# A change to a kernel

A Trainium2 kernel in Tile. Each change is traced through the code before it is run; then its result is given, and at the end why.

## The inputs

From the reference program:

~~~python
D_MODEL = 1024
BATCH = 1
SEQ = 512
DEPTH = 2
DEC_BATCH = 8
DEC_SEQ = 4
PAST_LEN = 4096
PAGE_SIZE = 128
N_MIXERS = 2
N_CONV_LAYERS = (DEPTH + 1) // 2
N_RET_LAYERS = DEPTH // 2
CONV_WIDTH = 3
N_HEADS = 4
QK_DIM = D_MODEL
HEAD_DK = QK_DIM // N_HEADS
V_DIM = 2 * D_MODEL
HEAD_DV = V_DIM // N_HEADS
RET_IN = 2 * QK_DIM + 2 * V_DIM
CHUNK = 128
D_FF = -(-8 * D_MODEL // (3 * 256)) * 256
RMS_EPS = 1e-6
GN_EPS = 1e-6
ROPE_BASE = 10000.0
kernel_name = "hybrid_shortconv_retention_decode_step"
_drawn_inputs = setup_inputs
def setup_inputs(seed: int = 0) -> dict:
    key = jax.random.key(seed)
    ks = jax.random.split(key, 16)
    nrm = jax.random.normal
    D = D_MODEL
    return {
        "x_prompt": nrm(ks[0], (BATCH, SEQ, D), jnp.float32),
        "x_sample": nrm(ks[1], (DEC_BATCH, DEC_SEQ, D), jnp.float32),
        "state_conv": nrm(ks[2], (N_CONV_LAYERS, DEC_BATCH, CONV_WIDTH - 1, D), jnp.float32),
        "state_ret": 0.5 * nrm(ks[3], (N_RET_LAYERS, DEC_BATCH, N_HEADS, HEAD_DK, HEAD_DV), jnp.float32),
        "norm_mix": 1.0 + 0.02 * nrm(ks[4], (DEPTH, D), jnp.float32),
        "norm_ffn": 1.0 + 0.02 * nrm(ks[5], (DEPTH, D), jnp.float32),
        "conv_w_in": nrm(ks[6], (N_CONV_LAYERS, D, 3 * D), jnp.float32) * D ** -0.5,
        "conv_w": nrm(ks[7], (N_CONV_LAYERS, CONV_WIDTH, D), jnp.float32) * CONV_WIDTH ** -0.5,
        "conv_w_out": nrm(ks[8], (N_CONV_LAYERS, D, D), jnp.float32) * D ** -0.5,
        "ret_w_in": nrm(ks[9], (N_RET_LAYERS, D, RET_IN), jnp.float32) * D ** -0.5,
        "ret_gn": 1.0 + 0.02 * nrm(ks[10], (N_RET_LAYERS, V_DIM), jnp.float32),
        "ret_w_out": nrm(ks[11], (N_RET_LAYERS, V_DIM, D), jnp.float32) * V_DIM ** -0.5,
        "ffn_w_gate": nrm(ks[12], (DEPTH, D, D_FF), jnp.float32) * D ** -0.5,
        "ffn_w_up": nrm(ks[13], (DEPTH, D, D_FF), jnp.float32) * D ** -0.5,
        "ffn_w_down": nrm(ks[14], (DEPTH, D_FF, D), jnp.float32) * D_FF ** -0.5,
        "final_norm": 1.0 + 0.02 * nrm(ks[15], (D,), jnp.float32),
    }
def setup_inputs(seed=0):
    import zlib
    import numpy as np
    out = dict(_drawn_inputs(seed))
    spreads = {}
    factors = {'norm_ffn': 3.157, 'ret_gn': 7.439, 'final_norm': 2.848}
    for name, (base, spread) in spreads.items():
        noise = np.random.default_rng([zlib.crc32(name.encode()), seed]).standard_normal(out[name].shape)
        drawn = base * np.exp(spread * noise) if base else spread * noise
        out[name] = __import__('jax').numpy.asarray(drawn.astype(out[name].dtype))
    for name, factor in factors.items():
        out[name] = (out[name] * factor).astype(out[name].dtype)
    return out
~~~

## The kernel

This version passes the check below. Parts that the changes do not touch are left out, as marked.

~~~python
from contextlib import ExitStack
import concourse.bass as bass
import concourse.tile as tile
from concourse import mybir
from concourse._compat import with_exitstack
F32 = mybir.dt.float32
F32R = mybir.dt.float32r
AF = mybir.ActivationFunctionType
ALU = mybir.AluOpType
P = 128
D = 1024
KT = D // P
SEQ = 512
NB = 8
DS = 4
NS = NB * DS
T = SEQ + NS
HT = T // 2
NH = 4
DV = 512
# ... lines 21 to 23 left out
KP = KT // 2
# ... lines 25 to 29 left out
LATE = 3
# ... lines 31 to 38 left out
def hybrid_decode_kernel(ctx: ExitStack, tc: tile.TileContext, a: dict, o: dict):
    nc = tc.nc
    const = ctx.enter_context(tc.tile_pool(name="const", bufs=1))
    resid = ctx.enter_context(tc.tile_pool(name="resid", bufs=1))
    wts = ctx.enter_context(tc.tile_pool(name="wts", bufs=3))
    uid = [0]
    def nm(s):
        uid[0] += 1
        return f"{s}_{uid[0]}"
    ps = ctx.enter_context(tc.tile_pool(name="ps", bufs=2, space=bass.MemoryType.PSUM))
    kinds, at = ["m"], [0]
    def wide(kind):
        kinds[0], at[0] = kind, 0
    def psum():
        kind = kinds[0][at[0] % len(kinds[0])]
        at[0] += 1
        if kind == "s":
            return [bank(), bank()]
        return ps.tile([P, 2, 512], F32, tag="mm", name=nm("mm"), bufs=2)
    def bank():
        return ps.tile([P, 512], F32, tag="sm", name=nm("sm"), bufs=4)
    def half(pt, hf):
        return pt[hf] if isinstance(pt, list) else pt[:, hf, :]
    def each(fn, pt, *aps):
        if isinstance(pt, list):
            for hf in range(2):
                fn(pt[hf][:, :HT], *[ap[:, hf, :] for ap in aps])
        else:
            fn(pt[:, :, :HT], *aps)
# ... lines 68 to 74 left out
    ones = const.tile([P, P], F32, tag="ones", name="ones")
    nc.vector.memset(ones, 1.0)
# ... lines 77 to 88 left out
    x = [resid.tile([P, T], F32, tag=f"x{k}", name=f"x{k}") for k in range(KT)]
    xh = [resid.tile([P, T], F32R, tag=f"xh{k}", name=f"xh{k}") for k in range(KT)]
    xl = [resid.tile([P, T], F32R, tag=f"xl{k}", name=f"xl{k}") for k in range(KT)]
    sqacc = resid.tile([P, T], F32, tag="sqacc", name="sqacc")
    sqlast = resid.tile([P, T], F32, tag="sqlast", name="sqlast")
    R = resid.tile([P, 2, HT], F32, tag="R", name="R")
# ... lines 95 to 98 left out
    def load_piece(src, n, parts=False, sw=None, keep=None, adding=False):
        if sw is None:
            w = wts.tile([P, n], F32, tag="w", name=nm("w"))
            wh, wl = parts2(n)
        else:
            w = sw.tile([P, n], F32, tag="w2", name=nm("w2"))
            wh, wl = parts2(n, sw, ("h2", "l2"))
        def load(c=slice(0, n), queue=nc.sync):
            last_load[0] = queue.dma_start(w[:, c], src[:, c])
        def parted(c=slice(0, n)):
            if adding:
                return split_adding(wh, wl, w, src)
            return split(wh[:, c], wl[:, c], w[:, c])
        if keep is not None:
            keep.append(w)
        if parts:
            return wh, wl, load, parted
        load()
        parted()
        return wh, wl
    last_product = [None]
    def mm3(out, lh, ll, rh, rl, start, stop):
        nc.tensor.matmul(out, lh, rh, start=start, stop=False, skip_group_check=True)
        nc.tensor.matmul(out, lh, rl, start=False, stop=False, skip_group_check=True)
        last_product[0] = nc.tensor.matmul(out, ll, rh, start=False, stop=stop, skip_group_check=True)
    def project(pt, wh, wl, off, ah, al, first=True, last=True, ks=None, hfs=(0, 1), weave=iter(())):
        ks = list(ks or range(len(ah)))
        for k in ks:
            c = slice(off + k * P, off + (k + 1) * P)
            for i, (w, act) in enumerate(((wh, ah), (wh, al), (wl, ah))):
                for hf in hfs:
                    last_product[0] = nc.tensor.matmul(
                        half(pt, hf)[:, :HT],
                        w[:, c],
                        act[k][:, hf * HT : (hf + 1) * HT],
                        start=(first and k == ks[0] and i == 0),
                        stop=(last and k == ks[-1] and i == 2),
                    )
            next(weave, None)
# ... lines 138 to 140 left out
    def split(dh, dl, src):
        h = nc.scalar.activation(dh, src, AF.Copy)
        last_low[0] = nc.vector.tensor_sub(dl, src, dh.bitcast(F32))
        return h
    def split_adding(dh, dl, w, src):
        nc.scalar.activation(dh, w, AF.Copy)
        nc.scalar.activation(dl, dh.bitcast(F32), AF.Copy, scale=-1.0)
        nc.gpsimd.dma_start(dl, src, accum_op=ALU.add)
    def split_x(kt, gain, c=slice(0, T)):
        h = nc.scalar.activation(xh[kt][:, c], x[kt][:, c], AF.Copy, scale=gain)
# ... lines 151 to 155 left out
    def square_sum(kt, pool, tag="sq", bufs=2, c=slice(0, T), first=0, last=KT - 1, add=None):
# ... lines 157 to 161 left out
        else:
            sq = pool.tile([P, T], F32, tag=tag, name=nm("sq"), bufs=bufs) if pool else sqlast
# ... lines 164 to 172 left out
    def rms_scale(sample=False, pt=None, rest=4):
        n = 6 if sample else 5
        pt = pt or psum()
        ms = half(pt, 0)[:, 496:502]
        cols = [slice(tt * P, (tt + 1) * P) for tt in range(4)] + [slice(T - P, T), slice(SEQ, T)]
        for tt in range(n):
            lhs = sqacc[:, cols[tt]]
            if tt == 5:
                lhs = sqlast[:, :P]
                nc.vector.tensor_copy(
                    lhs.rearrange("p (g c) -> p g c", c=NS),
                    sqacc[:, SEQ:].unsqueeze(1).to_broadcast([P, P // NS, NS]),
# ... lines 185 to 189 left out
        for _ in range(rest):
            yield
        for tt, hf, at, lo, hi in (
            (0, 0, 0, 0, P), (1, 0, P, 0, P), (2, 0, 2 * P, 0, HT - 2 * P),
            (2, 1, 0, HT - 2 * P, P), (3, 1, 3 * P - HT, 0, P), (4, 1, SEQ - HT, P - NS, P),
        ):
            spread(half(pt, hf)[:, at : at + hi - lo], tt, lo, hi)
        each(lambda p, r: nc.scalar.activation(r, p, AF.Copy), pt, R)
# ... lines 198 to 201 left out
    def residual(kt, pt):
        def add(p, xk):
            last_residual[0] = nc.vector.tensor_add(xk, xk, p)
        each(add, pt, halves(x[kt]))
    wide("mmss")
    with ExitStack() as c0:
        low = c0.enter_context(tc.tile_pool(name="cv0", bufs=1, reuse_waits="tile"))
        one = c0.enter_context(tc.tile_pool(name="cv1", bufs=1, reuse_waits="tile"))
        tp = c0.enter_context(tc.tile_pool(name="cv", bufs=2, reuse_waits="tile"))
        high = c0.enter_context(tc.tile_pool(name="cv2", bufs=1, side="right", reuse_waits="tile"))
        fs = one.tile([P, KT, NB, 6], F32, tag="fs", name="fs")
        cs = one.tile([P, KT, 18], F32, tag="cs", name="cs")
        R2 = one.tile([P, 2, HT], F32, tag="R2", name="R2")
        st = one.tile([P, KT, NB, 2], F32, tag="st", name="st")
        yhh = low.tile([P, KT, T], F32R, tag="yh", name="yh")
        yll = high.tile([P, KT, T], F32R, tag="yl", name="yl")
        yh, yl = [[t[:, k, :] for k in range(KT)] for t in (yhh, yll)]
        def start():
            pieces = [load_piece(a["cvin"][j], KT * P, parts=True) for j in range(3)]
            parts = [slice(0, P), slice(P, KP * P), slice(KP * P, KT * P)]
            nc.sync.dma_start(x[0], a["xT"][0])
            nc.scalar.dma_start(vec, a["vec"])
            pieces[0][2](parts[0])
            pieces[1][2](parts[0], nc.scalar)
            queued = last_load[0]
# ... lines 227 to 233 stand in the diff
            steps = [lambda c=slice(hf * HT, (hf + 1) * HT): split_x(0, g_mix(0, 0), c) for hf in range(2)]
            steps[1:1] = [lambda: pieces[0][3](parts[0])]
            steps += [lambda p=p: p[3](parts[0]) for p in pieces[1:]]
            for kt in range(1, KT):
                steps.append(lambda kt=kt: split_x(kt, g_mix(0, kt)))
                nc.sync.dma_start(x[kt], a["xT"][kt])
                if kt in (1, 3):
                    for p in pieces:
                        p[2](parts[1 + kt // 3])
                        steps.append(lambda p=p, kt=kt: p[3](parts[1 + kt // 3]))
# ... lines 244 to 253 left out
            pts = [psum() for _ in range(3)]
            for kt in range(KT):
                for p, pt in zip(pieces, pts):
                    project(pt, p[0], p[1], 0, xh, xl, kt == 0, kt == KT - 1, ks=[kt])
            return pts
        def products(f, weave=iter(())):
            pts = []
            for j in range(3):
                wh, wl = load_piece(a["cvin"][3 * f + j], KT * P)
                pt = psum()
                project(pt, wh, wl, 0, xh, xl, weave=weave)
                pts.append(pt)
            return pts
        def scaled(f, pts, raw=None):
            out = []
            for i, r in enumerate((R, R2)):
                d = raw[i] if raw else tp.tile([P, 2, HT], F32, tag=f"bc{i}", name=nm("bc"))
                if raw:
                    nc.vector.tensor_mul(d, d, r)
                else:
                    each(lambda p, di, ri: nc.vector.tensor_mul(di, p, ri), pts[i], d, r)
                out.append(d)
            return out
        def mix(f, pts, raw=None):
            bR, cR = scaled(f, pts, raw)
            ph = pts[2]
            u = tp.tile([P, 2 + T], F32, tag="u", name=nm("u"))
            nc.gpsimd.memset(u[:, 0:2], 0.0)
            each(lambda p, ui, ci: nc.vector.tensor_mul(ui, ci, p), ph, halves(u[:, 2:]), cR)
            nc.gpsimd.tensor_copy(
                fs[:, f, :, 2:6], u[:, 2 + SEQ :].rearrange("p (b s) -> p b s", b=NB)
            )
            y = tp.tile([P, T], F32, tag="y", name=nm("y"))
            ys = y[:, SEQ:].rearrange("p (b s) -> p b s", b=NB)
            nc.scalar.activation(y[:, :SEQ], u[:, 0:SEQ], AF.Copy, scale=w_cv(0, f))
            nc.vector.tensor_scalar_mul(ys, fs[:, f, :, 0:4], w_cv(0, f))
            for j in (1, 2):
                nc.vector.scalar_tensor_tensor(
                    y[:, :SEQ], u[:, j : j + SEQ], w_cv(j, f), y[:, :SEQ], op0=ALU.mult, op1=ALU.add
# ... lines 293 to 296 left out
            nc.gpsimd.tensor_copy(cs[:, f, 0:2], u[:, SEQ : SEQ + 2])
# ... lines 298 to 300 left out
            by = tp.tile([P, T], F32, tag="by", name=nm("by"))
            nc.vector.tensor_mul(by, y, bR.rearrange("p a b -> p (a b)"))
            split(yh[f], yl[f], by)
        steps = rms_scale()
        pts = [start()]
        raw = []
        for i in range(2):
            d = tp.tile([P, 2, HT], F32, tag=f"bc{i}", name=nm("bc"))
            each(lambda p, di: nc.scalar.activation(di, p, AF.Copy), pts[0][i], d)
            raw.append(d)
        pts.append(products(1, steps))
        nc.vector.tensor_mul(R2, R, R)
        mix(0, pts[0], raw)
        mix(1, pts[1])
# ... lines 315 to 318 left out
        for n in PAIRED[0]:
            wh, wl = load_piece(a["cvout"][n], KT * P)
            pt = psum()
            project(pt, wh, wl, 0, yh, yl)
            residual(n, pt)
# ... lines 324 to 332 left out
    def mixed(wh, wl, w, src):
        n = KP * P
        nc.scalar.activation(wh, w, AF.Copy)
        nc.vector.tensor_sub(wl[:, :n], w[:, :n], wh[:, :n].bitcast(F32))
        nc.scalar.activation(wl[:, n:], wh[:, n:].bitcast(F32), AF.Copy, scale=-1.0)
        nc.gpsimd.dma_start(wl[:, n:], src[:, n:], accum_op=ALU.add)
    def weights7(src1, src2, sw):
# ... lines 340 to 353 left out
        p2 = parts2(2 * n, sw, ("h2", "l2"))
        split(*p2, w2)
        p3 = parts2(2 * n)
        mixed(*p3, w3, src2)
        p4 = parts2(n, sw, ("h4", "l4"))
        split(*p4, w4)
        def part(p, at):
            return [t[:, at * n : (at + 1) * n] for t in p]
        return {
            1: part(p1, 0), 2: part(p1, 1), 6: part(p2, 0), 5: part(p2, 1),
            7: part(p3, 0), 4: part(p3, 1), 3: part(p4, 0),
        }
    OPERAND = {1: 0, 5: 1, 2: 2, 3: 3, 7: 4, 6: 5, 4: 6}
    class Job:
# ... lines 368 to 373 left out
        def product(self, out, which, first):
            wh, wl = self.w[which]
            at, n = OPERAND[which], len(self.oh)
            for k in range(n):
                c = slice(k * P, (k + 1) * P)
                for i, (w, b) in enumerate(((wh, self.oh), (wh, self.ol), (wl, self.oh))):
                    last = nc.tensor.matmul(
                        out, w[:, c], b[k][:, at, :],
# ... lines 382 to 384 left out
                if which not in (5, 6, 2):
                    with tc.issue_after(last.ins):
                        next(self.weave, None)
        def begin(self):
            self.a = bank()[:, :HT]
            self.product(self.a, 1, True)
            self.take("u1", self.a)
        def middle(self):
            for which in (5, 6) if self.lead else (6, 5):
                if which == 6:
                    self.product(self.a, 6, False)
                    self.take("u2", self.a)
                else:
                    self.c = bank()[:, :HT]
# ... lines 399 to 425 left out
    def summed(dst, finish):
        def take(what, src):
            d = dst()
            at = {"1": d[:, 0, :HT], "2": d[:, 0, HT:], "3": d[:, 1, HT:]}
# ... lines 430 to 436 left out
    def ffn(layer, next_gain):
        with ExitStack() as c1:
            tp = c1.enter_context(tc.tile_pool(name=f"ff{layer}", bufs=4, reuse_waits="tile"))
            sw = c1.enter_context(tc.tile_pool(name=f"sw{layer}", bufs=1, reuse_waits="tile"))
            fp = c1.enter_context(tc.tile_pool(name=f"ffp{layer}", bufs=2, reuse_waits="tile"))
            one = c1.enter_context(tc.tile_pool(name=f"ffo{layer}", bufs=1, reuse_waits="tile"))
            lp = c1.enter_context(tc.tile_pool(name=f"ffl{layer}", bufs=1, reuse_waits="tile"))
# ... lines 444 to 458 left out
            def operand(kt):
# ... lines 460 to 464 left out
                nc.scalar.activation(where, halves(x[kt]), AF.Copy, scale=g_ffn(layer, kt))
                return (operands_left if kt < KP else operands_rest)(f, oh[k], ol[k])
            def gate_up(m):
                made = {}
                def tile2(tag):
                    if tag not in made:
                        made[tag] = tp.tile([P, 2, T], F32, tag="gu", name=nm(tag))
                    return made[tag]
                def gate(what, src):
                    g = tile2("g")
                    r = R.rearrange("p a b -> p (a b)").unsqueeze(1).to_broadcast([P, 2, T])
                    if what == "c21":
                        nc.scalar.activation(g[:, 1, :HT], src, AF.Copy)
                    elif what == "c12":
                        nc.vector.tensor_mul(g, g, r)
                        nc.scalar.activation(g, g, AF.Silu)
                        nc.vector.tensor_mul(g, g, r)
                def up(what, src):
                    g, u = tile2("g"), tile2("u")
                    if what == "c21":
                        nc.vector.tensor_mul(u[:, 1, :HT], src, g[:, 1, :HT])
                    elif what == "c22":
                        nc.vector.tensor_mul(u[:, 1, HT:], u[:, 1, HT:], g[:, 1, HT:])
# ... lines 488 to 500 left out
            def group_weights(n, ms, spare=False):
                c = slice(ms[0] * P, (ms[-1] + 1) * P)
# ... lines 503 to 508 left out
            def down(ms, order):
# ... lines 510 to 514 left out
                for n in order[:lead]:
                    ahead[n] = group_weights(n, ms), psum()
                    project(ahead[n][1], *ahead[n][0], 0, ah, al, last=False, ks=older)
                for n in order:
                    if n in ahead:
                        (wh, wl), pt = ahead[n]
                        project(pt, wh, wl, 0, ah, al, first=False, ks=(g - 1, 2 * g - 1))
                    else:
                        wh, wl = group_weights(n, ms, ms[-1] < HJ - 1 and n % 2 == 1)
                        pt = psum()
                        project(pt, wh, wl, 0, ah, al)
                    residual(n, pt)
                    if ms[-1] == HJ - 1:
                        if next_gain is not None and n % KP not in held:
                            split_x(n, next_gain(n))
                        square_sum(n, tp, "gu", 4, first=order[0], last=made_in[-1])
                if next_gain is not None and ms[-1] == HJ - 1:
                    for n in order:
# ... lines 533 to 537 left out
            for kt in PAIRED[layer]:
                made = operand(kt)
                with ExitStack() as held:
                    if kt == KT - 1:
                        held.enter_context(tc.issue_after(made.ins))
                        held.enter_context(tc.issue_after(last_low[0].ins))
# ... lines 544 to 550 left out
            steps = rms_scale(rest=9)
# ... lines 552 to 559 left out
    def final(ms, acts, group_weights, fp, tp):
        ah, al = acts
        ws = [group_weights(n, ms) for n in range(KT - LATE, KT)]
        sums = {}
        def products(hf):
            c = slice(hf * HT, (hf + 1) * HT)
            for n in range(KT - LATE, KT):
                wh, wl = ws[n - KT + LATE]
                pt = [None, None]
                pt[hf] = bank()
                project(pt, wh, wl, 0, ah, al, hfs=(hf,))
                nc.vector.tensor_add(x[n][:, c], x[n][:, c], half(pt, hf)[:, :HT])
                square_sum(n, tp, "gu", 4, c=c, add=nc.vector)
                yield
        def gained(hf):
            c = slice(hf * HT, (hf + 1) * HT)
            y = [fp.tile([P, 4, HT], F32, tag="f", name=nm("ya")), tp.tile([P, 4, HT], F32, tag="gu", name=nm("yb"))]
            for kt in range(KT):
                with tc.issue_after(last_square[0].ins) if hf and kt == KT - 2 else ExitStack():
                    nc.scalar.activation(y[kt // 4][:, kt % 4, :], x[kt][:, c], AF.Copy, scale=g_fin(kt))
            return y
        def scale(hf):
            pt = bank()
            mq = pt[:, 496:499]
            for i, at in enumerate((0, P, HT - P)):
                cols = slice(hf * HT + at, hf * HT + at + P)
# ... lines 586 to 589 left out
            for i, (lo, hi) in enumerate(((0, P), (0, P), (3 * P - HT, P))):
                last_spread[0] = spread(pt[:, i * P : i * P + hi - lo], i, lo, hi)
            sums[hf] = pt[:, :HT]
        def out(hf, y, w):
            yy = y[w // 2][:, w % 2 * 2 : w % 2 * 2 + 2, :]
            if w == 0:
                with tc.issue_after(last_square[0].ins):
                    nc.scalar.activation(R[:, hf, :], sums[hf], AF.Copy)
                for i in range(2):
                    nc.gpsimd.tensor_tensor(yy[:, i, :], yy[:, i, :], R[:, hf, :], op=ALU.mult)
            else:
                nc.vector.tensor_mul(yy, yy, sums[hf].unsqueeze(1).to_broadcast([P, 2, HT]))
# ... lines 602 to 604 left out
        def idle(n, ins):
            with tc.issue_after(ins):
                wm = bank()
                for _ in range(n):
                    last_spread[0] = nc.tensor.matmul(wm[:, :P], ones, ones, start=True, stop=True)
# ... lines 610 to 619 left out
        rest = scale(1)
        with tc.issue_after(last_spread[0].ins):
            next(rest)
        idle(5, last_sum[1].ins)
        y1 = gained(1)
        out(0, y0, 2)
        out(0, y0, 3)
        drain(rest)
        for w in range(4):
            out(1, y1, w)
    ffn(0, lambda kt: g_mix(1, kt))
# ... lines 631 to 636 stand in the diff
        qm = one.tile([P, 2, 4, 2, 8], F32, tag="qm", name="qm")
        scp = one.tile([P, P], F32R, tag="scp", name="scp")
        nc.gpsimd.memset(scp.bitcast(F32), 0.0)
        nc.gpsimd.memset(qm, 0.0)
        places = one.tile([NS, 4, P], F32R, tag="places", name="places")
        with tc.issue_after(last_residual[0].ins):
            nc.vector.tensor_copy(places, cb[:NS, 800 : 800 + 4 * P].rearrange("p (w c) -> p w c", w=4))
        sum4 = one.tile([P, NS], F32R, tag="sum4", name="sum4")
        part4 = one.tile([P, 2, NS], F32, tag="part4", name="part4")
        for i in range(2):
            nc.vector.tensor_add(
                part4[:, i, :], ident[:, 2 * i * NS : (2 * i + 1) * NS], ident[:, (2 * i + 1) * NS : (2 * i + 2) * NS]
            )
        nc.vector.tensor_add(sum4, part4[:, 0, :], part4[:, 1, :])
        xs = one.tile([P, KT, NS], F32, tag="xs", name="xs")
        for kt in range(KT):
            nc.vector.tensor_scalar_mul(xs[:, kt, :], x[kt][:, SEQ:], g_mix(1, kt))
        def grouped(t):
            return t.rearrange("p (g c) -> p g c", g=4)
        def placed(out, hi, lo, w):
            nc.tensor.matmul(out, places[:, 2 * w, :], hi, start=True, stop=False)
            nc.tensor.matmul(out, places[:, 2 * w + 1, :], lo, start=False, stop=True)
        cos, sin = sqacc, sqlast
        def token_tiles(tt):
# ... lines 661 to 671 stand in the diff
            steps = rms_scale(True, [bank(), bank()])
            ws = [load_piece(a["rtqk"][0, 2 + dt], KT * P) for dt in range(2)]
            pts = [psum() for _ in ws]
            for part in (MADE[:KP], MADE[KP:]):
                for (wh, wl), pt in zip(ws, pts):
                    first = part[0] == MADE[0]
                    project(pt, wh, wl, 0, xh, xl, first, not first, ks=part, weave=iter(()) if first else steps)
            qw, qpt = load_piece(a["rtqk"][0, 0], KT * P), [bank(), bank()]
            project(qpt, *qw, 0, xh, xl, weave=steps)
            drain(steps)
            for i, t in enumerate((cos, sin)):
                nc.sync.dma_start(t, a["rope"][i])
            for which in (1, 0):
                qk_scale(st, which)
                for dt in range(2 if which else 1):
                    qk_rotate(st, which, dt, pts[dt] if which else qpt)
        def qk_scale(st, which):
            gi = halves(st["gt"][:, which, :])
            nc.vector.tensor_mul(gi, gi, R)
        def qk_project(h, st, which, dt, inside=None):
            wh, wl = load_piece(a["rtqk"][h, which * 2 + dt], KT * P)
            pt = [bank(), bank()] if inside else psum()
            if inside:
                project(pt, wh, wl, 0, xh, xl, last=False, ks=range(KP))
                inside()
                project(pt, wh, wl, 0, xh, xl, first=False, ks=range(KP, KT))
            else:
                project(pt, wh, wl, 0, xh, xl)
            qk_rotate(st, which, dt, pt)
        def qk_rotate(st, which, dt, pt):
            r = st["rot"][which]
            each(
                lambda p, ri, gi: nc.vector.tensor_mul(ri, p, gi), pt, halves(r[:, dt, :]), halves(st["gt"][:, which, :])
            )
# ... lines 706 to 712 stand in the diff
            nc.vector.tensor_mul(r[:, 1, :], r[:, 1, :], cos)
            nc.vector.tensor_sub(r[:, 0, :], r[:, 0, :], t0)
# ... lines 715 to 722 stand in the diff
            pv = [bank() for _ in range(4)]
            pvs = psum()
            raw = []
            for c in range(4):
                wh, wl = load_piece(a["rtv"][h, c], 2 * DV, keep=raw)
                for k2 in range(2):
                    kt = 2 * c + k2
                    cw = slice(k2 * DV, (k2 + 1) * DV)
                    for tt in range(4):
# ... lines 732 to 735 left out
                if c % 2:
                    for g in range(4):
                        kt = 2 * c - 2 + g
                        nc.tensor.matmul(
                            pvs[g * NS : (g + 1) * NS, 0, :], xs[:, kt, :],
                            raw[kt // 2][:, kt % 2 * DV : (kt % 2 + 1) * DV],
                            start=(c == 1), stop=(c == 3), skip_group_check=True,
                        )
                if c == 1:
                    qk_split(h, st, 1)
                    qk_split(h, st, 0)
                    sample_scores(h, st)
                    for dt in range(2):
                        qsrc = st["rot"][0][:, dt, SEQ:].rearrange("p (g r s) -> p g r s", g=4, r=2)
                        for r in range(2):
                            nc.vector.tensor_scalar_mul(
# ... lines 752 to 765 stand in the diff
            for tt in range(4):
                nc.scalar.activation(vh[:, tt, :], pv[tt], AF.Copy, scale=rN[:, tt : tt + 1])
                nc.vector.scalar_tensor_tensor(
                    vl[:, tt, :], pv[tt], rN[:, tt : tt + 1], vh[:, tt, :].bitcast(F32),
                    op0=ALU.mult, op1=ALU.subtract,
                )
            st["v"] = (vh, vl, v2)
        def keys(h, st):
            krot = st["rot"][1]
            pt = psum()
# ... lines 776 to 784 left out
            pt = psum()
            for dt in range(2):
                nc.tensor.transpose(pt[:NS, 0, token_tiles(dt)], krot[:, dt, SEQ:], ident)
            k2 = tp.tile([NS, 2, 2 * P], F32R, tag="vs", name=nm("k2"), bufs=1)
            split(k2[:, 0, :], k2[:, 1, :], pt[:NS, 0, : 2 * P])
            st["kn"] = (knh, knl, k2)
        def state(h, st, c):
            knh, knl, k2 = st["kn"]
            vh, vl, v2 = st["v"]
            if c == 0:
                st["state"] = [bank(), bank()]
                st["mid"] = [
                    tp.tile([P, 2, DV], F32R, tag=t, name=nm("mid"), bufs=1) for t in ("rot0", "mid")
                ]
            for dt, pt in enumerate(st["state"]):
                for jt in (2 * c, 2 * c + 1):
                    at = slice((jt % 2) * 256 + dt * P, (jt % 2) * 256 + (dt + 1) * P)
                    mm3(
                        pt, knh[:, jt // 2, at], knl[:, jt // 2, at],
                        vh[:, jt, :], vl[:, jt, :], jt == 0, jt % 2 == 1,
                    )
            for dt, pt in enumerate(st["state"]):
                if c == 0:
                    split(st["mid"][0][:, dt, :], st["mid"][1][:, dt, :], pt)
                else:
                    so = tp.tile([P, DV], F32, tag="yn", name=nm("so"), bufs=2)
                    nc.scalar.activation(so, pt, AF.Copy)
                    nc.sync.dma_start(o["retp"][h, dt], so)
        def sample_operands(h, st):
            k2, v2 = st["kn"][2], st["v"][2]
            pt = psum()
            placed(pt[:, 0, :], *v2, 0)
            placed(pt[:, 1, : 2 * P], k2[:, 0, :], k2[:, 1, :], 1)
            vs = tp.tile([P, DV], F32R, tag="vs", name=nm("vs"), bufs=1)
            nc.scalar.activation(vs, pt[:, 0, :], AF.Copy)
# ... lines 820 to 823 left out
        def gate_project(h, st, n, inside=None):
            if n == 0:
                st["gate"] = tp.tile([P, 4, T], F32, tag="gate", name=nm("gate"), bufs=1)
            wh, wl = load_piece(a["rtg"][h, n], KT * P)
            pt = [bank(), bank()] if inside else psum()
            if inside:
                project(pt, wh, wl, 0, xh, xl, last=False, ks=range(KP))
                inside()
                project(pt, wh, wl, 0, xh, xl, first=False, ks=range(KP, KT))
            else:
                project(pt, wh, wl, 0, xh, xl)
            g = halves(st["gate"][:, n, :])
            each(lambda p, gi, r: nc.vector.tensor_mul(gi, p, r), pt, g, R)
            nc.scalar.activation(g, g, AF.Silu)
            nc.scalar.activation(g, g, AF.Copy, scale=g_ret(h * 4 + n))
        def scores(h, st, c):
# ... lines 840 to 843 left out
            pt = bank()
            cs = slice(c * 256, (c + 1) * 256)
            for i in range(2):
                js = token_tiles(2 * c + i)
                for dt in range(2):
                    mm3(
                        pt[:, i * 256 : (i + 1) * 256], kh[:, dt, js], kl[:, dt, js],
                        qh[:, dt, cs], ql[:, dt, cs], dt == 0, dt == 1,
                    )
            sf = tp.tile([P, 384], F32, tag="rt0", name=nm("sf"), bufs=1)
# ... lines 854 to 867 stand in the diff
            vh, vl, _ = st["v"]
            qh, ql = st["q"]
            mh, ml = st["mid"]
            c = it // 2
            pt = bank()
            ts_ = token_tiles(it)
            for dt in range(2 * c):
                mm3(pt, qh[:, dt, ts_], ql[:, dt, ts_], mh[:, dt, :], ml[:, dt, :], dt == 0, False)
            for jt in range(2 * c, it + 1):
                at = token_tiles((it % 2) if jt % 2 == 0 else 2)
                mm3(
                    pt, st["sh"][:, c, at], st["sl"][:, c, at], vh[:, jt, :], vl[:, jt, :], jt == 0, jt == it,
                )
            return pt
        def gated(h, st, yn, it, pt=None):
            pt = bank() if pt is None else pt
            for n in range(4):
                last_product[0] = nc.tensor.transpose(pt[:, token_tiles(n)], yn[:, token_tiles(n)], ident)
            if it < 4:
                gs = st["gate"][:, :, token_tiles(it)]
                nc.vector.tensor_mul(gs, gs, pt.rearrange("p (n t) -> p n t", n=4))
            else:
                gs = st["gate"][:, :, SEQ:].rearrange("p n (g c) -> p n g c", g=4)
                ys = pt.rearrange("p (n g c) -> p n g c", n=4, g=4)[:, :, :, 0:8]
                nc.vector.tensor_mul(gs, gs, ys)
        def gated_pair(h, st, *pair):
            pt = psum()
            for i, (yn, it) in enumerate(pair):
                gated(h, st, yn, it, pt[:, i, :])
        def sample_scores(h, st):
            qrot, krot = st["rot"]
            pt = psum()
            for dt in range(2):
                nc.tensor.matmul(
                    pt[:NS, 0, :NS], krot[:, dt, SEQ:], qrot[:, dt, SEQ:], start=(dt == 0), stop=(dt == 1)
                )
            ss = tp.tile([NS, NS], F32, tag="ss", name=nm("ss"), bufs=1)
            nc.vector.tensor_mul(ss, pt[:NS, 0, :NS], mask_s[:NS])
            s2 = tp.tile([NS, 2, NS], F32R, tag="s2", name=nm("s2"), bufs=1)
            split(s2[:, 0, :], s2[:, 1, :], ss)
            placed(pt[:, 1, :NS], s2[:, 0, :], s2[:, 1, :], 1)
            nc.scalar.activation(grouped(scp)[:, :, 0:8], grouped(pt[:, 1, :NS]), AF.Copy)
        rets_in = a["rets"].rearrange("(g r) h d p v -> r h d p g v", r=2)
        rets_out = o["rets"].rearrange("(g r) h d p v -> r h d p g v", r=2)
        def states_load(h, st, i):
            r, dt = RD[i]
            S = st["S"][i] = sp.tile([P, 4, DV], F32, tag="S", name=nm("S"))
            nc.sync.dma_start(S, rets_in[r, h, dt])
        def sample_outputs(h, st, i):
            r, dt = RD[i]
            if i == 0:
                st["po"] = bank()
                nc.tensor.matmul(st["po"], scp, st["vs"], start=True, stop=False, skip_group_check=True)
            for g in range(4):
                last_product[0] = nc.tensor.matmul(
                    st["po"][32 * g : 32 * g + 8, :], qm[:, dt, g, r, :], st["S"][i][:, g, :],
                    start=False, stop=(i == 3), skip_group_check=True,
                )
        def states_update(h, st, i):
            r, dt = RD[i]
            S, vs, kns = st["S"][i], st["vs"], st["kns"]
            pus = [psum() for _ in range(2)]
            with tc.issue_after(last_product[0].ins):
                for g in range(4):
                    gs = slice(32 * g, 32 * g + 32)
                    nc.tensor.matmul(
                        pus[g // 2][:, g % 2, :], kns[gs, r, token_tiles(dt)], vs[gs, :], start=True, stop=True
                    )
            for w, pu in enumerate(pus):
                Si = S[:, 2 * w : 2 * w + 2, :]
                nc.vector.scalar_tensor_tensor(Si, Si, _gamma(h) ** 4, pu, op0=ALU.mult, op1=ALU.add)
            nc.sync.dma_start(rets_out[r, h, dt], S)
        def out_project(h, st, rest=None):
            yhh = vp.tile([P, 4, T], F32R, tag="vyh", name=nm("yh"), bufs=1)
# ... lines 942 to 968 stand in the diff
        qk_project(0, st, 0, 1)
        for h in range(NH):
            more = h + 1 < NH
            value(h, st)
            st["S"] = {}
            for i in range(3):
                states_load(h, st, i)
            gate_project(h, st, 0)
            sample_operands(h, st)
# ... lines 978 to 982 left out
            if more:
                gate_project(h, st, 2)
                gate_project(h, st, 3)
            sample_outputs(h, st, 0)
            states_update(h, st, 0)
            states_load(h, st, 3)
            yn0 = normalized(inner(h, st, 0))
            sample_outputs(h, st, 1)
# ... lines 991 to 998 stand in the diff
                with tc.issue_after(last_product[0].ins):
                    qk_project(h + 1, nxt, 1, 0)
                with tc.issue_after(last_product[0].ins):
                    gated_pair(h, st, (yn0, 0), (yn1, 1))
                sample_outputs(h, st, 3)
                p3 = inner(h, st, 3)
                yn2 = normalized(p2)
                yns = normalized(st["po"])
                states_update(h, st, 2)
                def inside():
                    states_update(h, st, 3)
                    gated(h, st, yn2, 2)
                qk_project(h + 1, nxt, 1, 1, inside)
                yn3 = normalized(p3)
                gated_pair(h, st, (yns, 4), (yn3, 3))
                qk_project(h + 1, nxt, 0, 0)
# ... lines 1015 to 1033 stand in the diff
    half = P
    inv = np.power(np.float32(10000.0), -np.arange(half, dtype=np.float32) / np.float32(half)).astype(np.float32)
    pos = np.concatenate([np.arange(SEQ), np.tile(PAST + np.arange(DS), NB)]).astype(np.float32)
    ang = (inv[:, None] * pos[None, :]).astype(np.float32).astype(np.float64)
    rope = np.stack([np.cos(ang), np.sin(ang)]).astype(np.float32)
    tp, ts = np.arange(SEQ), np.tile(np.arange(DS), NB)
    gtab = np.zeros((NH, 2, T))
    for h in range(NH):
        g = _gamma(h)
        gtab[h, 0] = np.concatenate([g ** (tp - (SEQ - 1.0)), g ** (ts - (DS - 1.0))])
        gtab[h, 1] = np.concatenate([g ** (SEQ - 1.0 - tp), g ** (DS - 1.0 - ts)]) / 16.0
    gtab = np.ascontiguousarray(np.broadcast_to(gtab[:, None], (NH, P, 2, T))).astype(np.float32)
# ... lines 1046 to 1048 left out
    n = np.arange(NS)
    cb[:NS, 512:544] = (n[:, None] // DS == n[None] // DS) & (n[:, None] <= n[None])
# ... lines 1051 to 1054 left out
    for w, at in enumerate(((0, 2), (1,), (0, 1), (2,))):
        cb[:NS, 800 + w * P : 800 + (w + 1) * P] = here & np.isin(place, at)
# ... lines 1057 to 1059 left out
def kernel(**inputs):
# ... lines 1061 to 1065 left out
    w = {k: np.asarray(v) for k, v in inputs.items()}
# ... lines 1067 to 1069 left out
    def tiles(v):
        return v.reshape(-1, P).T
    xs = np.concatenate([w["x_prompt"].reshape(SEQ, D), w["x_sample"].reshape(NS, D)])
# ... lines 1073 to 1089 left out
    rtv = rin[:, 2048:4096].reshape(4, 2, P, NH, DV).transpose(3, 0, 2, 1, 4).reshape(NH, 4, P, 2 * DV)
    rtg = pieces(rin[:, 4096:6144], KT).reshape(NH, 4, P, D)
    rout = np.stack(
        [pieces(w["ret_w_out"][0][h * DV : (h + 1) * DV], 4) for h in range(NH)]
# ... lines 1094 to 1101 left out
    st = w["state_conv"][0].reshape(NB, 2, KT, P).transpose(3, 2, 0, 1)
    rets = w["state_ret"][0].reshape(NB, NH, 2, P, DV)
    ins = {
        "xT": xs.T.reshape(KT, P, T), "vec": vec, "cb": cb, "st": st, "cvin": cvin,
        "cvout": pieces(w["conv_w_out"][0], KT), "ffgu": gu, "ffdn": dn, "rope": rope, "gtab": gtab,
        "rtqk": np.concatenate([q, k], axis=1), "rtv": rtv, "rtg": rtg, "rtout": rout, "rets": rets,
    }
    outs = {
        "yT": (2, P, KT, HT), "conv": (P, KT, 18), "retp": (NH, 2, P, DV), "rets": (NB, NH, 2, P, DV),
# ... lines 1111 to 1114 left out
    for name, v in ins.items():
# ... lines 1116 to 1118 left out
    for name, shape in outs.items():
# ... lines 1120 to 1124 left out
    y = got["yT"].transpose(0, 3, 2, 1).reshape(T, D)
    conv = got["conv"].transpose(2, 1, 0).reshape(18, D)
    retp = got["retp"].reshape(1, 1, NH, 256, DV)
    rets_o = got["rets"].reshape(1, NB, NH, 256, DV)
    return (
        np.ascontiguousarray(y[:SEQ]).reshape(1, SEQ, D),
        np.ascontiguousarray(y[SEQ:]).reshape(NB, DS, D),
# ... lines 1132 to 1136 left out
~~~

## The check

Each version is built for the chip and then run in the instruction-level simulator with its race detector on. The run must end, and the outputs must be finite and agree with the reference within bounds. A version can fail by a data race, a semaphore race, a deadlock, NaN or inf, wrong values, a read of memory that it has not written, or a refusal by the build. The simulator fills memory that was never written with NaN and refuses most reads of bytes that still belong to an earlier tile. Tile gives a tile its slot at its first write; tiles of one tag take their slots in the order in which the code first writes them, while other ready work may be reordered; a deadlock over slots is found when the kernel is built.

## Change 1, to the kernel above

~~~diff
--- before.py
+++ after.py
@@ -227,7 +227,7 @@
             pieces[2][2](parts[0])
             with tc.issue_after(queued.ins):
                 warm = one.tile([P, 1], F32, tag="warm", name="warm")
-                nc.scalar.activation(warm, ones[:, 0:1], AF.Copy)
+                nc.scalar.activation(warm, ones[:, 0:1], AF.Silu)
             wm = bank()
             for _ in range(WARM):
                 nc.tensor.matmul(wm[:, :P], ones, ones, start=True, stop=True)
@@ -631,6 +631,7 @@
     with ExitStack() as c2:
         wide("m")
         vp = c2.enter_context(tc.tile_pool(name="rtv", bufs=1, reuse_waits="tile"))
+        ep = c2.enter_context(tc.tile_pool(name="rte", bufs=1, reuse_waits="tile"))
         tp = c2.enter_context(tc.tile_pool(name="rt", bufs=2, reuse_waits="tile"))
         one = c2.enter_context(tc.tile_pool(name="rt1", bufs=1, reuse_waits="tile"))
         sp = c2.enter_context(tc.tile_pool(name="st", bufs=3, reuse_waits="tile"))
@@ -661,11 +662,11 @@
             return slice(tt * P, (tt + 1) * P)
         def qk_start(h):
             st = {}
-            gt = tp.tile([P, 2, T], F32, tag="gt", name=nm("gt"), bufs=1)
+            gt = ep.tile([P, 2, T], F32, tag="gt", name=nm("gt"), bufs=1)
             nc.sync.dma_start(gt, a["gtab"][h])
             st["gt"] = gt
             st["rot"] = [
-                tp.tile([P, 2, T], F32, tag=f"rot{w}", name=nm("rot"), bufs=1) for w in range(2)
+                pool.tile([P, 2, T], F32, tag=f"rot{w}", name=nm("rot"), bufs=1) for w, pool in enumerate((tp, ep))
             ]
             return st
         def qk_first(st):
@@ -706,7 +707,7 @@
             if dt == 0:
                 return
             t0 = tp.tile([P, T], F32, tag="rt0", name=nm("rt0"), bufs=1)
-            t1 = tp.tile([P, T], F32, tag="rt1", name=nm("rt1"), bufs=1)
+            t1 = ep.tile([P, T], F32, tag="rt1", name=nm("rt1"), bufs=1)
             nc.vector.tensor_mul(t1, r[:, 0, :], sin)
             nc.vector.tensor_mul(r[:, 0, :], r[:, 0, :], cos)
             nc.vector.tensor_mul(t0, r[:, 1, :], sin)
@@ -715,8 +716,9 @@
             nc.vector.tensor_add(r[:, 1, :], r[:, 1, :], t1)
         def qk_split(h, st, which):
             r = st["rot"][which]
-            th = tp.tile([P, 2, SEQ], F32R, tag=f"qkh{which}", name=nm("qkh"), bufs=1)
-            tl = tp.tile([P, 2, SEQ], F32R, tag=f"qkl{which}", name=nm("qkl"), bufs=1)
+            pool = ep if which else tp
+            th = pool.tile([P, 2, SEQ], F32R, tag=f"qkh{which}", name=nm("qkh"), bufs=1)
+            tl = pool.tile([P, 2, SEQ], F32R, tag=f"qkl{which}", name=nm("qkl"), bufs=1)
             split(th, tl, r[:, :, :SEQ])
             st["qk"[which]] = (th, tl)
         def value(h, st):
@@ -752,14 +754,14 @@
                                 qm[:, dt, :, r, 4 * r : 4 * r + 4], qsrc[:, :, r, :], _gamma(h) ** 4
                             )
                     keys(h, st)
-            v4 = tp.tile([P, 2, DV], F32R, tag="rot1", name=nm("v4"), bufs=1)
+            v4 = ep.tile([P, 2, DV], F32R, tag="rot1", name=nm("v4"), bufs=1)
             nc.scalar.activation(v4[:, 0, :], pvs[:, 0, :], AF.Copy, scale=rN[:, 5:6])
             nc.vector.scalar_tensor_tensor(
                 v4[:, 1, :], pvs[:, 0, :], rN[:, 5:6], v4[:, 0, :].bitcast(F32), op0=ALU.mult, op1=ALU.subtract
             )
             for i in range(2):
                 nc.tensor.matmul(pvs[:NS, 1, :], sum4, v4[:, i, :], start=(i == 0), stop=(i == 1))
-            v2 = [tp.tile([NS, DV], F32R, tag=f"rt{i}", name=nm("v2"), bufs=1) for i in range(2)]
+            v2 = [pool.tile([NS, DV], F32R, tag=f"rt{i}", name=nm("v2"), bufs=1) for i, pool in enumerate((tp, ep))]
             split(*v2, pvs[:NS, 1, :])
             vh = vp.tile([P, 4, DV], F32R, tag="vyh", name=nm("vh"), bufs=1)
             vl = vp.tile([P, 4, DV], F32R, tag="vyl", name=nm("vl"), bufs=1)
@@ -854,14 +856,15 @@
             nc.vector.tensor_mul(sf[:, :256], pt[:, :256], mask_p[:, :256])
             nc.vector.tensor_mul(sf[:, 256:], pt[:, 384:], mask_p[:, :P])
             split(st["sh"][:, c, :], st["sl"][:, c, :], sf)
-        def normalized(src, tag="yn"):
+        def normalized(src, yn=None):
             bst = tp.tile([P, 6], F32, tag="bst", name=nm("bst"))
             mv = tp.tile([P, 2], F32, tag="mv", name=nm("mv"))
             rs = tp.tile([P, 1], F32, tag="rs", name=nm("rs"))
             nc.vector.bn_stats(bst, src)
             nc.vector.bn_aggr(mv, bst)
             rsqrt(rs, mv[:, 1:2], 1)
-            yn = tp.tile([P, DV], F32, tag=tag, name=nm("yn"), bufs=2 if tag == "yn" else 1)
+            if yn is None:
+                yn = tp.tile([P, DV], F32, tag="yn", name=nm("yn"), bufs=2)
             nc.vector.tensor_scalar(yn, src, mv[:, 0:1], rs, op0=ALU.subtract, op1=ALU.mult)
             return yn
         def inner(h, st, it):
@@ -942,27 +945,37 @@
             yll = vp.tile([P, 4, T], F32R, tag="vyl", name=nm("yl"), bufs=1)
             yh = [yhh[:, n, :] for n in range(4)]
             yl = [yll[:, n, :] for n in range(4)]
+            cut = 2 * P
             def split_gated(c):
                 for n in range(4):
                     split(yh[n][:, c], yl[n][:, c], st["gate"][:, n, c])
-            split_gated(slice(0, HT if rest else T))
+            def part(pt, w, n, c):
+                for k in range(4):
+                    at = slice((n % 2 * 4 + k) * P, (n % 2 * 4 + k + 1) * P)
+                    mm3(
+                        pt[:, : c.stop - c.start], w[0][:, at], w[1][:, at], yh[k][:, c], yl[k][:, c], k == 0, k == 3
+                    )
+            order = (0, 1, 4, 5, 2, 3, 6, 7)
+            ws, parts = {}, {}
+            split_gated(slice(0, cut if rest else T))
             wide("m" if rest else "mms")
-            for n2 in (0, 2, 1, 3):
-                wh, wl = load_piece(a["rtout"][h, n2], 2 * 4 * P, adding=rest is not None and n2 > 0)
-                pts = []
-                for n in range(2):
-                    pts.append(psum())
-                    if n2 == 0 and rest:
-                        rest[n]()
-                        project(pts[n], wh, wl, n * 4 * P, yh, yl, hfs=(0,))
-                    else:
-                        project(pts[n], wh, wl, n * 4 * P, yh, yl)
-                        residual(2 * n2 + n, pts[n])
-                if n2 == 0 and rest:
-                    split_gated(slice(HT, T))
-                    for n in range(2):
-                        project(pts[n], wh, wl, n * 4 * P, yh, yl, hfs=(1,))
-                        residual(n, pts[n])
+            for i, n in enumerate(order):
+                if i % 2 == 0:
+                    ws[n // 2] = load_piece(a["rtout"][h, n // 2], 2 * 4 * P, adding=rest is not None and n > 0)
+                if rest and i < 3:
+                    parts[n] = psum() if i < 2 else [bank(), bank()]
+                    part(half(parts[n], 0), ws[n // 2], n, slice(0, cut))
+                    if i == 2:
+                        rest()
+                        split_gated(slice(cut, T))
+                        for m, pt in parts.items():
+                            part(half(pt, 1), ws[m // 2], m, slice(cut, T))
+                            for c, b in ((slice(0, cut), 0), (slice(cut, T), 1)):
+                                nc.vector.tensor_add(x[m][:, c], x[m][:, c], half(pt, b)[:, : c.stop - c.start])
+                    continue
+                pt = psum()
+                project(pt, *ws[n // 2], n % 2 * 4 * P, yh, yl)
+                residual(n, pt)
             wide("m")
         st = qk_start(0)
         qk_first(st)
@@ -991,8 +1004,8 @@
             yn1 = normalized(inner(h, st, 1))
             states_update(h, st, 1)
             sample_outputs(h, st, 2)
-            p2 = inner(h, st, 2)
             if more:
+                p2 = inner(h, st, 2)
                 nxt = qk_start(h + 1)
                 for which in (1, 0):
                     qk_scale(nxt, which)
@@ -1015,19 +1028,21 @@
                 qk_project(h + 1, nxt, 0, 1)
                 out_project(h, st)
             else:
-                yn2 = normalized(p2, "gt")
                 gate_project(h, st, 2, lambda: states_update(h, st, 2))
                 def inside():
                     sample_outputs(h, st, 3)
                     states_update(h, st, 3)
                 gate_project(h, st, 3, inside)
-                yns = normalized(st["po"], "rot1")
+                p2, p3 = inner(h, st, 2), inner(h, st, 3)
+                free = sp.tile([P, 4, DV], F32, tag="S", name=nm("yn"))
+                yns, yn2 = normalized(st["po"], free[:, 0, :]), normalized(p2, free[:, 1, :])
                 gated_pair(h, st, (yn0, 0), (yn1, 1))
-                gated(h, st, yn2, 2)
-                p3 = inner(h, st, 3)
-                gated(h, st, yns, 4)
                 yn3 = normalized(p3)
-                out_project(h, st, [lambda: None, lambda: gated(h, st, yn3, 3)])
+                def rest():
+                    gated(h, st, yns, 4)
+                    gated(h, st, yn2, 2)
+                    gated(h, st, yn3, 3)
+                out_project(h, st, rest)
             st = nxt
     ffn(1, None)
 def _tables(np):
~~~

### Trace

1. Hunks in order.
   - `warm` is computed with Silu instead of Copy.
   - A pool `ep` is opened between `vp` and `tp`.
   - `gt`, `rot1` (krot and v4), `rt1` (t1 and the second v2), `qkh1` and `qkl1` move from `tp` to `ep`.
   - `normalized` takes a destination AP in place of a tag.
   - `out_project` is re-cut at column 256, with `part`, `order`, `ws` and `parts`.
   - `p2 = inner(h, st, 2)` moves into the `more` branch. The last head computes p2 and p3 after both gate projections, puts yns and yn2 in a fifth `S` tile, and passes one `rest` function.

2. Silu on `ones[:, 0:1]`. `nc.vector.memset(ones, 1.0)` writes the input, and Silu(1) is finite. Nothing printed reads `warm`. Silu is used in `gate_project` too. The Trainium skill (ScalarE: Activation LUTs) says cheap functions such as copy sit in every table set, so Copy after Silu needs no other set. The harm could only be in time.

3. Does `ep` cost space? Its tags hold 4352 (gt) + 4352 (rot1) + 2176 (rt1) + 4096 + 4096 (qkh1, qkl1) = 19072 bytes per partition, all with bufs=1. The same five tags leave `tp` in the printed lines. The old `normalized(p2, "gt")` and `normalized(..., "rot1")` would have kept `gt` and `rot1` alive in `tp`, but both calls are gone. An unseen `tp` user of such a tag (lines 776-784, 820-823, 840-843) would add that tag again. Those lines are left out and the total cannot be formed, so this stays a residual risk.

4. Sharing inside the moved tags. krot and v4 are both `ep.tile(... tag="rot1")`, so they still rotate through one slot. v4's first write follows `qk_split(h, st, 1)`, `sample_scores` and `keys`, the printed readers of krot. The v2 pair comes from `enumerate((tp, ep))`, giving rt0 from `tp` and rt1 from `ep`, which matches t0 and t1. The `st["rot"]` list has index 0 in `tp` and 1 in `ep`; mid's `rot0` is still in `tp`. Names are consistent.

5. Last head, PSUM `sm` slots (4). Before the branch, po is open. The old code also held p2; now it does not. `gate_project(h, st, 2, ...)` writes two banks, making 3 in use. Gate 3 writes two more: one is free at once, and the other waits for gate 2's `tensor_mul`, which depends on nothing later. Then p2 and p3 are written: po + p2 + p3 = 3, with gate 3's banks released by its multiplies. Could state banks still be open? The old branch held po, p2 and two gate banks, which is all four, so no state pair can have been held across there. No cycle appears.

6. Are the operands of the delayed `inner(…, 2)` still alive? It reads `st["q"]`, `mid`, `sh`, `sl`, `vh` and `vl`. Between the old and new place stand only gate projections (`wts`, the existing `gate` tile), `sample_outputs(3)` and the updates of S2 and S3. None writes a qkh0, rot0, mid or vyh tile. `yhh` with tag `vyh` is first written in `out_project`, after both inners in code, so the slot wait covers vh.

7. The `free` tile. The `S` slots are S0→0, S1→1, S2→2, S3→0 (after update 0), and `free` is fifth →1. S1's last access is the output DMA in `states_update(h, st, 1)`, already issued. Its first write is `normalized(st["po"], free[:, 0, :])`, and po was closed by `sample_outputs(h, st, 3)` with `stop=(i == 3)` inside gate 3. Slices 0 and 1 are [128, 512], the shape of a yn tile. Only those two are read, by transposes, and both are fully written by `tensor_scalar`. No unwritten byte is touched.

8. The `yn` tag has bufs=2. yn0 and yn1 hold the slots, and yn3 needs yn0's. `gated_pair(h, st, (yn0, 0), (yn1, 1))` comes before `yn3 = normalized(p3)` and needs one `mm` slot, freed by update 3's `scalar_tensor_tensor`. It does not need p3's bank, so nothing circles.

9. `out_project` with `rest`.
   - `split_gated(slice(0, 256))` reads gate tiles 0 and 1, both already gated.
   - i=0, n=0: ws[0] is loaded without adding; `part` writes 256 columns of half 0 in an `mm` tile.
   - i=1, n=1: offsets (4+k)*128, the second `mm` tile.
   - i=2, n=4: ws[2] is loaded with adding; k offsets 0..3 go into one `sm` bank. `rest()` then takes three `sm` banks in turn for its, 4, 2 and 3. Only `parts[4][0]` is held beside them.
   - `parts[4][1]` is requested early but gets its slot at its first write, after `rest`, when a gated bank is free.

   So neither `mm` nor `sm` blocks: gated uses `bank()`, not the two full `mm` slots.

10. Are the columns covered before their reads? `rest` gates 512:544, 256:384 and 384:512, and `split_gated(slice(256, 544))` then fills yh and yl. The second `part` writes 288 columns, 1152 bytes, within a 2048-byte bank. The adds cover x[m] at 0:256 and 256:544 with widths 256 and 288. In `mm3` start is true only at k == 0 on the first product. The halves are separate banks, so under the skill's PSUM rule one half's clearing start cannot clear the other's bits. Each add is VectorE with one PSUM input, which is legal.

11. Remaining trips: i=3, n=5 takes `psum()` after the adds release an `mm` tile and uses ws[2] with offset 512. i=4 loads ws[1] (n=2) and i=6 loads ws[3] (n=6), both adding. All eight n occur once: 0, 1, 4, 5, 2, 3, 6, 7. At most two weight pieces are needed together against three slots. With `rest` None the sequence of loads, `psum()` calls under "mms" and residuals equals the old n2 order 0, 2, 1, 3.

12. Bypassing `residual` leaves `last_residual` stale only until n=5 calls it. `states_update` orders after `last_product[0]`, set earlier by `project`, `sample_outputs` or `mm3`, so those edges point backwards. `st = nxt` in the last head uses the binding from head 2.

13. Weighing: the riskiest new access is the write of yns and yn2 into the fifth `S` tile. The slot's release after S1's `nc.sync.dma_start(rets_out[r, h, dt], S)` closes it. The bank budget in `out_project` closes by counting, and the column ranges cover every token once. What remains is the unseen tag use behind `ep`. The forecast is a pass.

Verdict before the run: it passes the check (chance of passing: 83 in 100).

### Result

The version passed the check.

## Why change 1 passed

A near version deadlocked:

~~~text
DeadlockException: Deadlock detected!
Tile wh_1299_11238 (needed by I-11241, InstActivation from kernel.py::146) is waiting for a slot of tag 'wh' of pool 'wts' (bufs=3); all of that tag's slots are held by wh_1281_11033, wh_1286_11065, wh_1294_11179.
Tile w_1329_11436 (needed by I-11440, InstDMACopy from kernel.py::344) is waiting for a slot of tag 'w' of pool 'wts' (bufs=3); all of that tag's slots are held by w_1298_11237, w_1315_11391, w_1316_11392.
Tile mm_1290_11085 (needed by I-11086, InstMatmult from kernel.py::888) is waiting for a slot of tag 'mm' of pool 'ps' (bufs=2); all of that tag's slots are held by mm_1283_11038, mm_1284_11051.
[cut]
~~~

From that version to this one:

~~~diff
--- before.py
+++ after.py
@@ -1040,5 +1040,6 @@
                 yn3 = normalized(p3)
                 def rest():
-                    gated_pair(h, st, (yns, 4), (yn2, 2))
+                    gated(h, st, yns, 4)
+                    gated(h, st, yn2, 2)
                     gated(h, st, yn3, 3)
                 out_project(h, st, rest)
~~~

The place most easily broken is the PSUM budget while `rest()` runs inside the last head's `out_project`. After `wide("m")`, every `psum()` draws from tag `mm`, which has two slots. `parts[0]` and `parts[1]` take both. Each needs its second half, written by `part(half(pt, 1), ...)` after `split_gated(slice(cut, T))`, before its `tensor_add` lines can release it. That split reads the columns that `rest()` gates.

The passing version keeps `rest()` off that tag: `gated(h, st, yns, 4)` and `gated(h, st, yn2, 2)` call `bank()`, tag `sm`, four slots, of which `parts[4][0]` holds one.

The near version called `gated_pair(h, st, (yns, 4), (yn2, 2))`, whose `pt = psum()` asks for a third `mm` tile. Its message says `mm_1290_11085`, needed by I-11086, an InstMatmult, waits while `mm_1283_11038` and `mm_1284_11051` hold both slots. Line 888, counted from the diff, is the transpose in `gated`, and the numbering of the names fits the order of the calls: 1283 and 1284 are `parts[0]` and `parts[1]`, and 1290 is the pair's transpose target. The holders wait for the gated columns and the gating waits for a holder. The `wh` and `w` waits likely follow from it.

The rule comes from the code's `bufs=2` and the message. The build found the deadlock, so no program reached a chip.

The trace in hindsight. The forecast was right, and step 9 decided it: "gated uses `bank()`, not the two full `mm` slots". Recounted, `mm` holds `parts[0]` and `parts[1]`, and `sm` holds `parts[4][0]` plus the banks `gated` takes. One premise is false: step 5 says that the old branch held po, p2 and two gate banks, all four, but `yn2 = normalized(p2, "gt")` stood before `gate_project(h, st, 2, ...)` there, so p2's bank could be released before the gate banks were taken. Its conclusion survives, since po, two gate banks and a state pair would be five banks against four. Step 13 names the fifth `S` tile as the riskiest access, while the near run broke on the `mm` slots; it still lists that budget as closed. Step 5's claim that no state pair is open across the branch is an inference resting on left-out lines, as is step 3's space doubt; the pass settles both for the build.

To carry over. When an accumulation is split around a callback that produces its later operands, count the PSUM slots of each tag held across the callback, and check that the callback takes none from a tag all of whose slots are held and released only after it.
